# A change to a kernel

A Trainium2 kernel in raw Bass. Each change is traced through the code before it is run; then its result is given, and at the end why.

## The inputs

From the reference program:

~~~python
D_MODEL = 1024
BATCH = 1
SEQ = 256
DEPTH = 1
D_MIX = D_MODEL
HEAD_DIM = 64
D_ATTN = D_MIX // 2
D_CONV = D_MIX - D_ATTN
N_HEADS = D_ATTN // HEAD_DIM
N_KV = 2
HPG = N_HEADS // N_KV
KV_DIM = N_KV * HEAD_DIM
N_MIX_GROUPS = D_MIX // HEAD_DIM
CONV_WIDTH = 3
CMP_LEN = 32
CMP_STRIDE = 16
CMP_HIDDEN = 256
SLC_LEN = 64
N_SELECT = 16
WINDOW = 512
Q_BLOCK = 128
N_BUCKETS = 32
MAX_DISTANCE = 128
N_GROUPS = 8
EXPERTS_PER_GROUP = 8
N_EXPERTS = N_GROUPS * EXPERTS_PER_GROUP
TOP_K = 2
D_EXPERT = D_MODEL // 2
MOE_BLOCK = 128
FORCED_SCORE = 1e4
EPS = 1e-6
N_IN = D_ATTN + 6 * KV_DIM + 3 * N_HEADS + 3 * D_CONV
DEPTH_2 = 2
GRID_W = 64
CTX_LEN = 256
FOURIER_HEADS = 4
FOURIER_HEAD_DIM = D_MODEL // 8
FOURIER_WIDTH = FOURIER_HEADS * FOURIER_HEAD_DIM
N_Q_HEADS = (D_MODEL // 2) // HEAD_DIM
N_KV_HEADS = 2
GQA_GROUP = N_Q_HEADS // N_KV_HEADS
ATTN_WIDTH = N_Q_HEADS * HEAD_DIM
KV_WIDTH = N_KV_HEADS * HEAD_DIM
Q_END = FOURIER_WIDTH + ATTN_WIDTH
WINDOW_2 = 128
def setup_inputs(seed=0):
    out = dict(first_inputs(seed))
    for name, value in second_inputs(seed + 1).items():
        if name != "x":
            out[name + "_2"] = value
    return out
def setup_inputs(seed=0):
    import zlib
    import numpy as np
    out = dict(_drawn_inputs(seed))
    spreads = {}
    factors = {'b_ada': 3.81,
     'norm1_w': 5.698,
     'q_norm_w': 8.0,
     'k_norm_w': 8.0,
     'cmp_pos_k': 8.0,
     'cmp_pos_v': 3.447,
     'out_norm_w': 7.807,
     'norm2_w': 8.0,
     'b_group': 8.0,
     'b_expert': 8.0,
     'ctx_2': 3.863,
     'norm_mix_g_2': 10.471,
     'norm_ffn_g_2': 9.528,
     'attn_sink_2': 8.0,
     'ada_b_2': 2.675,
     'pool_scale_2': 5.573}
    for name, (base, spread) in spreads.items():
        noise = np.random.default_rng([zlib.crc32(name.encode()), seed]).standard_normal(out[name].shape)
        drawn = base * np.exp(spread * noise) if base else spread * noise
        out[name] = jnp.asarray(drawn.astype(out[name].dtype))
    for name, factor in factors.items():
        out[name] = (out[name] * factor).astype(out[name].dtype)
    return out
~~~

## The kernel

This version passes the check below. Parts that the changes do not touch are left out, as marked.

~~~python
import math
from contextlib import ExitStack
import numpy as np
import concourse.bass as bass
from concourse import mybir
F32 = mybir.dt.float32
F32R = mybir.dt.float32r
I32 = mybir.dt.int32
ACT = mybir.ActivationFunctionType
ALU = mybir.AluOpType
AX = mybir.AxisListType
P = 128
T = 256
NT = T // P
D = 1024
KD = D // P
HD = 64
NH = 8
NKV = 2
PAIRS = NH // NKV
EPS = 1e-6
NEG = -1.0e30
SCALE = HD ** -0.5
CMP_STRIDE, CMP_LEN = 16, 32
NC = (T - CMP_LEN) // CMP_STRIDE + 1
LPAIRS = CMP_LEN // 2
CMP_HID = 256
NB = 32
TABW = 448
C1, C0 = 384, 416
# ... lines 31 to 40 left out
NS = 6
CHUNK = 4096
# ... lines 43 to 58 left out
for _n, _w in [("cosn", 512), ("sinn", 512), ("cosd", 128), ("nsind", 128), ("pool", 2048), ("rcos", 64),
               ("rsin", 64), ("wmask", 512)]:
# ... lines 61 to 69 stand in the diff
RE = RK + 1
RM = RE + 3 * E
RL1 = RM + 6
RMO = RL1 + 12
# ... lines 74 to 77 left out
class Chain:
    def __init__(self, eng, sem):
        self.eng, self.sem, self.n, self.i = eng, sem, 0, None
# ... lines 81 to 85 left out
    def enter(self, i, per):
        self.before, self.n, self.i, self.per = self.n, 0, i, per
    def leave(self, times):
        assert self.n == self.per, (self.n, self.per)
        self.n, self.i = self.before + times * self.per, None
def build(nc, A, out):
    with ExitStack() as ctx:
# ... lines 93 to 100 left out
        sem = lambda n: ctx.enter_context(nc.semaphore(n))
# ... lines 102 to 108 left out
        modrow = sb("modrow", [P, 3 * 1536])
# ... lines 110 to 121 left out
        ps = ctx.enter_context(nc.psum_tensor("ps", [P, 8, 512], F32))
        epsc = small[:, 0:1]
# ... lines 124 to 127 left out
        SS = small[:, 24:48]
        RS = small[:, 48:72]
        nM = small[:, 72:84].rearrange("p (h b i) -> p h b i", h=2, b=3)
        SM = small[:, 84:96].rearrange("p (h b i) -> p h b i", h=2, b=3)
        CO = small[:, 96:108].rearrange("p (h b i) -> p h b i", h=2, b=3)
        sd24 = small[:, 112:136]
        G3 = small[:, 136:184].rearrange("p (h b i) -> p h b i", h=8, b=3)
        sd2 = small[:, 184:186]
        def C(n):
            return con[:, CON[n][0]:CON[n][1]]
        def V(n):
            return vec[:, VEC[n][0]:VEC[n][1]]
        ident, ones, tri = C("ident"), C("ones"), C("tri")
# ... lines 141 to 147 left out
        ksv = take(512).rearrange("p (t n) -> p t n", t=NT)
        kwg = take(560).rearrange("p (t n) -> p t n", t=NT)
        kTs, kTw = take(256), take(256)
        zone = take(3104)
        bT = zone[:, 0:1024].rearrange("p (f t) -> p f t", f=4)
        cT = zone[:, 1024:2048].rearrange("p (f t) -> p f t", f=4)
        vT = zone[:, 2048:2048 + 4 * 258].rearrange("p (f t) -> p f t", f=4)
        L = zone[:, 0:4 * TABW].rearrange("p (a n) -> p a n", a=4)
        PTs = zone[:, 1792:2816].rearrange("p (h n) -> p h n", h=2)
        hTf = hT[:, :, :].rearrange("p k t -> p (k t)")
        PTw = hTf[:, 0:768].rearrange("p (h n) -> p h n", h=2)
        qT = hTf[:, 768:1024]
        qn = hTf[:, 1024:1280].rearrange("p (t h d) -> p t h d", t=2, h=2)
        xnf = xn[:, :, :].rearrange("p t d -> p (t d)")
        sq = xnf[:, 0:1024]
        attn = xnf[:, 0:1024].rearrange("p (i h d) -> p i h d", i=2, h=NH)
        Ot = xnf[:, 1024:1792].rearrange("p (h b i d) -> p h b i d", h=2, b=3, i=2)
        kvT2 = xnf[:, 1024:2048].rearrange("p (v g t) -> p v g t", v=2, g=2)
        blk = take(2 * LPAIRS * 2 * NC).rearrange("p (v m g n) -> p v m g n", v=2, m=LPAIRS, g=2)
        hidS = xnf[:, 1024:1536]
        hidT = xnf[:, 1536:1664].rearrange("p (v n) -> p v n", v=4)
        kcn = xnf[:, 1664:1792]
        vc = take(256).rearrange("p (i g d) -> p i g d", i=2, g=2)
        kcT = take(16)
        tab = take(NH * TABW).rearrange("p (h n) -> p h n", h=NH)
# ... lines 173 to 230 left out
        loaded = [sem(f"ring_loaded{s}") for s in range(NS)]
        ring_used = sem("ring_used")
        con_in, x_in, bias_in, bias2_in, tab_in, misc_in, btab_out, out_done = map(
            sem, ["con_in", "x_in", "bias_in", "bias2_in", "tab_in", "misc_in", "btab_out", "out_done"])
        zeroed, cond_ready = sem("zeroed"), sem("cond_ready")
        chainD, chainD2, chainA = sem("chain_dve"), sem("chain_dve2"), sem("chain_act")
# ... lines 237 to 243 stand in the diff
                  "kc_ready"])
        tabr_mm, tabr_ev = sem("tabr_mm"), sem("tabr_ev")
        head_ss, head_sd, k_n, k_tr, k_ready = map(sem, ["head_ss", "head_sd", "k_n", "k_tr", "k_ready"])
        q_normed = sem("q_normed")
        a_qn, a_qtr, a_qT, a_s, a_w, a_M, a_E, a_T, a_P, a_O, a_done = map(
            sem, ["a_qn", "a_qtr", "a_qT", "a_s", "a_w", "a_M", "a_E", "a_T", "a_P", "a_O", "a_done"])
        at_n, at_tr, at_mix = map(sem, ["at_n", "at_tr", "at_mix"])
        g_mm, g_ev = sem("g_mm"), sem("g_ev")
# ... lines 252 to 270 left out
        first, later = Signals("first"), Signals("later")
        ov_loaded = [sem(f"ov_loaded{s}") for s in range(NS)]
        ov_used = sem("ov_used")
        first.loaded, first.used, first.before = loaded, ring_used, NS + RE
        later.loaded, later.used, later.before = ov_loaded, ov_used, NS
        def chunk_slot(n):
            return ring[:, n % NS, :]
        def done(eng, n, i=None):
            eng.wait_ge(ring_used, NS + n + 1 if i is None else i * NS + (NS + n + 1))
# ... lines 280 to 283 left out
        def _(sp):
            def load(n, src, w, i=None, per=NS):
                sp.wait_ge(ring_used, n + 1 if i is None else i * per + (n + 1))
                sp.dma_start(chunk_slot(n)[:, 0:w], src).then_inc(loaded[n % NS], 16)
            sp.dma_start(con[:, :], A["con"]).then_inc(con_in, 16)
            sp.dma_start(vec[:, :], A["vec"]).then_inc(con_in, 16)
            sp.dma_start(x[:, :, :], A["x"].rearrange("(t p) d -> p t d", p=P)).then_inc(x_in, 16)
            span = lambda w, a, b: (w[:, KD * a:KD * b], KD * (b - a))
            front = {n: (A["w_ada"][c], CHUNK) for c, n in enumerate(RA)}
            front.update({n: span(A["w_in"], IN_CUTS[c], IN_CUTS[c + 1]) for c, n in enumerate(RW)})
# ... lines 294 to 305 stand in the diff
            def quad_loads(i):
                for n in range(UNITS):
                    first.units(sp, i, n - NS + 1)
                    src = A[("w1", "w3", "w2")[n // 4]][bass.ds(i, 1), n % 4].rearrange("q p n -> p (q n)")
                    sp.dma_start(chunk_slot(RE + n), src).then_inc(loaded[(RE + n) % NS], 16)
# ... lines 311 to 322 left out
            sp.wait_ge(ov_ready, 1)
            nov = sp.value_load(ovi[0:1, 2 * OVR:2 * OVR + 1], min_val=0, max_val=NOV)
            with sp.If(nov > 0):
                sp.wait_ge(ring_used, NS + RE + 3 * E)
                with sp.Fori(0, OVR // QD) as i:
                    overflow_loads(i)
                sp.wait_ge(ov_used, NS + 3 * OVR)
# ... lines 330 to 336 stand in the diff
                g = NF * l + c
                s, v = g % 2, 16 * (g // 2 + 1)
                if g < 2:
                    sp.wait_ge(ring_used, NS + (RMO - 3, RMO + 1)[g])
                else:
                    sp.wait_ge(f_h, 2 * g - 2 if i is None else i * 4 + (2 * g - 2))
                part = lambda w: (w[l][c] if i is None else
                                  w[l][bass.ds(i * 2 + c, 1)].rearrange("c p n -> p (c n)"))
                sp.dma_start(w13[s], part(A["f13"])).then_inc(w13_in[s], 16)
# ... lines 346 to 371 left out
        def _(act):
# ... lines 373 to 393 left out
            def norm_out(u, b0):
                act.wait_ge(nrm_tr, u + 1)
                act.wait_ge(mod_ready, u + 1 + (u > 3))
                for k in range(KD // 2, KD):
                    last = nc.scalar.activation(hT[:, k, :], ps[:, b0 + k // 2, (k % 2) * T:(k % 2 + 1) * T], ACT.Identity,
                                                scale=Acol[:, k:k + 1], bias=Bcol[:, k:k + 1])
# ... lines 400 to 408 left out
            for h in range(NH):
                src = btab[h, 127:127 + P * 383].rearrange("(p w) -> p w", w=383)[:, 0:256]
                act.dma_start(tab[:, h, 0:256], src).then_inc(tab_in, 16)
            act.dma_start(cw2[:, 0, :, :].rearrange("p j n -> p (j n)"), A["cmp_k_w2"]).then_inc(misc_in, 16)
            act.dma_start(cw2[:, 1, :, :].rearrange("p j n -> p (j n)"), A["cmp_v_w2"]).then_inc(misc_in, 16)
            act.dma_start(wr.rearrange("p k n -> p (k n)"), A["wr"]).then_inc(misc_in, 16)
            act.dma_start(brB[:, :], A["br"].partition_broadcast(P)).then_inc(misc_in, 16)
            act.wait_ge(zeroed, 6)
# ... lines 417 to 480 stand in the diff
            act.wait_ge(at_mix, 1)
            act.dma_start(conb, A["conb"]).then_inc(block2_in, 16)
            act.dma_start(sinkB, A["sink"].partition_broadcast(P)).then_inc(block2_in, 16)
            act.wait_ge(context_in, 16)
            for t in range(NT):
                last = nc.scalar.activation(xnf[:, 1024:2048], ctx_in[:, t, :], ACT.Square, accum_out=cssc[:, t:t + 1])
                link(last)
            nc.scalar.activation(cexc, cssc, ACT.Sqrt, scale=1.0 / D, bias=epsc).then_inc(cx_sd, 1)
            act.wait_ge(cx_tr, 1)
            act.wait_ge(cx_mod, 1)
            for k in range(KD):
                last = nc.scalar.activation(ctxT[:, k, :], ps[:, k // 2, (k % 2) * T:(k % 2 + 1) * T], ACT.Identity,
                                            scale=AcolC[:, k:k + 1], bias=BcolC[:, k:k + 1])
# ... lines 494 to 536 left out
            def queries2(i, u):
                if u:
                    act.wait_ge(b_qtr, i * 2 + 1)
                one = bass.ds(i * 2 + u, 1)
# ... lines 541 to 593 left out
        def _(dve):
            link = Chain(dve, chainD)
            tt, ts, stt = nc.vector.tensor_tensor, nc.vector.tensor_scalar, nc.vector.scalar_tensor_tensor
# ... lines 597 to 609 left out
            def high_w(n, w):
                dve.wait_ge(ring_used, n + 2)
                dve.wait_ge(loaded[n % NS], 16 * (n // NS + 1))
                high(ringR[:, (n + 1) % NS, 0:KD * w], chunk_slot(n)[:, 0:KD * w]).then_inc(loaded[(n + 1) % NS], 16)
            def low_w(n, w):
                dve.wait_ge(loaded[(n + 1) % NS], 16 * ((n + 1) // NS + 1))
                low(ringR[:, n % NS, 0:KD * w], chunk_slot(n)[:, 0:KD * w], ringR[:, (n + 1) % NS, 0:KD * w]
                    ).then_inc(w_low, 1)
            def split_w(n, w):
                high_w(n, w)
                low_w(n, w)
# ... lines 621 to 639 left out
            def ada_round(r, bank):
                done(dve, RA[4 * r + 3])
                m = modrow[:, r * 512:(r + 1) * 512]
                tt(m, ps[:, bank, :], m, ALU.add).then_inc(ada_ev, 1)
            norm(0)
            dve.wait_ge(bias_in, 16)
            ada_round(0, 0)
            columns(0, 0, 4, 2, 1)
            dve.wait_ge(col_ev, 1)
# ... lines 649 to 659 stand in the diff
                for g in range(2):
# ... lines 661 to 663 left out
            last.then_inc(win_dve, 1)
            dve.wait_ge(win_dve, 1)
            for v in range(2):
                pos = V("posk" if v == 0 else "posv")
                for g in range(2):
                    for half in range(2):
                        src = kvT2[:, v, g, 16 * half:16 * half + 240].rearrange("p (n m) -> p m n", m=16)[:, 0:16:2, :]
# ... lines 671 to 703 stand in the diff
            link(last)
            for j in (1, 0):
                for f in range(4):
# ... lines 707 to 799 stand in the diff
            at3 = attn.rearrange("p j h d -> p (j h) d")
# ... lines 801 to 807 stand in the diff
            for j in range(4):
                last = ts(mixT[:, j, :], ps[:, 2 + j // 2, (j % 2) * T:(j % 2 + 1) * T], V("outn")[:, j:j + 1], None, ALU.mult)
            last.then_inc(at_mix, 1)
            nc.vector.memset(Ye, 0.0).then_inc(acc_zero, 1)
            stt(AcolC, ctxcol[:, 8:16], 1.0, V("nmix0"), ALU.add, ALU.mult)
# ... lines 813 to 1118 left out
        def _(pe):
            mm, tr = nc.tensor.matmul, nc.tensor.transpose
# ... lines 1121 to 1123 left out
            def ada_chunk(n, bank, s, cset, i=None):
                arrived(n, i)
                w = ring_view(n, KD)
                for k in range(KD):
                    for j in range(4):
                        last = mm(ps[32 * j:32 * j + 32, bank + s // 4, (s % 4) * P:(s % 4 + 1) * P], cond[:, cset, k, :],
                                  w[:, k, j * P:(j + 1) * P], start=(k == 0), stop=(k == KD - 1))
                last.then_inc(ring_used, 1)
# ... lines 1132 to 1166 left out
            def product(o, h, w, h_first, split):
                for n, (a, b) in enumerate(((0, 0), (1, 0), (0, 1))):
                    if split and n:
                        pe.wait_ge(*split[n - 1])
                    for k in range(KD):
                        ops = (h[a](k), w[b](k))
                        last = mm(o, *(ops if h_first else ops[::-1]), start=(n == 0 and k == 0),
                                  stop=(n == 2 and k == KD - 1))
# ... lines 1175 to 1181 stand in the diff
                for t in range(NT):
# ... lines 1183 to 1188 stand in the diff
                wH, wL = parts_of(n, w)
                for f in range(tiles):
                    c = slice(f * P, (f + 1) * P)
                    last = product(ps[:, b0 + f // 2, (f % 2) * T:(f % 2 + 1) * T],
                                   (lambda k: hh[:, k, :], lambda k: hl[:, k, :]),
# ... lines 1194 to 1259 stand in the diff
                        mm(ps[:, b0 + h, 0:256], qT[r, P:T], kT[r, :], start=True, stop=True)
                        last = mm(ps[:, b0 + h, 256:384], qT[r, 0:P], kT[r, 0:P], start=True, stop=True)
                        if b == 0:
# ... lines 1263 to 1270 stand in the diff
                            last = tr(ps[:, b0 + h, c * P:(c + 1) * P], L[:, 2 * b + h, c * P:(c + 1) * P], ident)
# ... lines 1272 to 1280 stand in the diff
                        mm(o(0, ii), PTs[0:47, h, 384:512], vc[0:47, ii, h, :], start=True, stop=True)
                    for b, (PT, kv) in enumerate(((PTs, ksv), (PTw, kwg))):
                        vv = [kv[:, t, P + h * HD:P + (h + 1) * HD] for t in range(NT)]
                        mm(o(1 + b, 0), PT[:, h, 0:P], vv[0], start=True, stop=False)
# ... lines 1285 to 1310 stand in the diff
            def project_out(n0, src, b0, ks, first, tiles=(0, 1), parts=(0, 1)):
# ... lines 1312 to 1645 left out
    kn = a["k_norm_w"][0]
# ... lines 1647 to 1679 left out
    A = {k: nc.dram_tensor(f"in_{k}", v.shape, F32, kind="ExternalInput").ap() for k, v in arrays.items()}
# ... lines 1681 to 1684 left out
~~~

## The check

Each version is built for the chip and then run in the instruction-level simulator with its race detector on. The run must end, and the outputs must be finite and agree with the reference within bounds. A version can fail by a data race, a semaphore race, a deadlock, NaN or inf, wrong values, a read of memory that it has not written, or a refusal by the build. The simulator fills memory that was never written with NaN and refuses most reads of bytes that still belong to an earlier tile.

## Change 1, to the kernel above

~~~diff
--- before.py
+++ after.py
@@ -61,9 +61,9 @@
     CONB[_n] = (_at, _at + _w)
     _at += _w
 NCONB = _at
-RA = (0, 1, 2, 3, 12, 13, 14, 15, 20, 21, 24, 25)
-RW = (4, 6, 8, 10, 16, 18)
-RC = 22
+RA = (0, 1, 2, 3, 6, 7, 10, 11, 16, 17, 20, 21)
+RW = (24, 4, 22, 8, 14, 18)
+RC = 12
 RL0 = 26
 RO = RL0 + 12
 RK = RO + 2
@@ -237,7 +237,7 @@
         ada_ev, col_tr, col_ev = map(sem, ["ada_ev", "col_tr", "col_ev"])
         nrm_sq, nrm_xn, nrm_tr, nrm_hT = map(sem, ["nrm_sq", "nrm_xn", "nrm_tr", "nrm_hT"])
         x_new, mod_ready = sem("x_new"), sem("mod_ready")
-        win_act, win_dve = map(sem, ["win_act", "win_dve"])
+        win_act, win_dve, q_first = map(sem, ["win_act", "win_dve", "q_first"])
         cv_sq, cv_sum, cv_sd, cv_y, cv_mix = map(sem, ["cv_sq", "cv_sum", "cv_sd", "cv_y", "cv_mix"])
         blk_ready, hid_act, hidT_tr, hidT_ev, kc_mm, kc_n, kc_tr, kc_ready = map(
             sem, ["blk_ready", "hid_act", "hidT_tr", "hidT_ev", "kc_mm", "kc_n", "kc_tr",
@@ -294,12 +294,8 @@
             front.update({RC: (A["cmp_k_w1"], CHUNK), RC + 1: (A["cmp_v_w1"], CHUNK)})
             for n in sorted(front):
                 load(n, *front[n])
-            def ada_loads(l, n):
-                with sp.Fori(0, 2) as i:
-                    for s in range(NS):
-                        one = A["ada_w_2"][bass.ds(i * NS + (l * 12 + s), 1)]
-                        load(n + s, one.rearrange("c p n -> p (c n)"), CHUNK, i)
-            ada_loads(0, RL0)
+            for c in range(12):
+                load(RL0 + c, A["ada_w_2"][c], CHUNK)
             for c in range(2):
                 load(RO + c, A["w_out"][c], CHUNK)
             load(RK, *span(A["mix_in"], MIX_CUTS[2], MIX_CUTS[3]))
@@ -330,7 +326,10 @@
             sp.end_ifs()
             for c in range(3):
                 load(RM + 2 * c, *span(A["mix_in"], MIX_CUTS[c], MIX_CUTS[c + 1]))
-            ada_loads(1, RL1)
+            with sp.Fori(0, 2) as i:
+                for c in range(NS):
+                    one = A["ada_w_2"][bass.ds(i * NS + (12 + c), 1)]
+                    load(RL1 + c, one.rearrange("c p n -> p (c n)"), CHUNK, i)
             for c in range(2):
                 load(RMO + c, A["mix_out"][c], CHUNK)
             def ffn_step(l, c, i=None):
@@ -417,64 +416,69 @@
             for l in range(1, 3):
                 act.dma_start(modrow[0:P:32, l * 1536:(l + 1) * 1536], A["adab"][l]).then_inc(bias2_in, 16)
             act.dma_start(modrow[1:P:32, 1536:3072], A["adab"][1]).then_inc(bias2_in, 16)
-            done(act, RW[0])
-            for t in range(NT):
-                last = nc.scalar.activation(q[:, t, :], ps[:, t, :], ACT.Copy)
-            last.then_inc(win_act, 1)
             done(act, RW[1])
             nc.scalar.activation(ksv, ps[:, 3, :].rearrange("p (t n) -> p t n", t=NT), ACT.Copy).then_inc(win_act, 1)
+            done(act, RW[3])
+            nc.scalar.activation(bT, ps[:, 0:2, :].rearrange("p b (f t) -> p (b f) t", f=2), ACT.Copy).then_inc(win_act, 1)
+            done(act, RC + 1)
+            nc.scalar.activation(hidS[0:30, :], ps[0:30, 7, :], ACT.Silu).then_inc(hid_act, 1)
+            done(act, RW[4])
+            nc.scalar.activation(cT, ps[:, 4:6, :].rearrange("p b (f t) -> p (b f) t", f=2), ACT.Copy).then_inc(win_act, 1)
+            act.wait_ge(head_ss, 1)
+            nc.scalar.activation(sd24[0:NC, 0:2], SS[0:NC, 0:2], ACT.Sqrt, scale=1.0 / HD,
+                                 bias=epsc[0:NC]).then_inc(head_sd, 1)
+            act.wait_ge(cv_y, 1)
+            nc.scalar.activation(sq.rearrange("p (f t) -> p f t", f=4), cT, ACT.Square).then_inc(cv_sq, 1)
             done(act, RW[2])
             for t in range(NT):
-                last = nc.scalar.activation(kwg[:, t, :], ps[:, 4 + t, 0:280], ACT.Copy)
-            link(last)
+                last = nc.scalar.activation(kwg[:, t, :], ps[:, 2 + t, 0:280], ACT.Copy)
+            last.then_inc(win_act, 1)
+            act.wait_ge(cv_sum, 1)
+            nc.scalar.activation(sq, ps[:, 0:2, :].rearrange("p b n -> p (b n)"), ACT.Sqrt, scale=1.0 / HD,
+                                 bias=epsc).then_inc(cv_sd, 1)
+            act.wait_ge(head_ss, 2)
+            nc.scalar.activation(sd24[:, 16:24], SS[:, 16:24], ACT.Sqrt, scale=1.0 / HD, bias=epsc).then_inc(head_sd, 1)
+            for t in range(NT):
+                if t == 0:
+                    act.wait_ge(q_first, 1)
+                else:
+                    done(act, RW[0])
+                nc.scalar.activation(q[:, t, :], ps[:, 4 + t, :], ACT.Copy).then_inc(win_act, 1)
+                act.wait_ge(head_ss, 3 + t)
+                nc.scalar.activation(sd24[:, 8 * t:8 * t + 8], SS[:, 8 * t:8 * t + 8], ACT.Sqrt, scale=1.0 / HD,
+                                     bias=epsc).then_inc(head_sd, 1)
+            q5 = q.rearrange("p t (h i d) -> p t h i d", h=2, d=HD)
+            def queries(u):
+                if u:
+                    act.wait_ge(a_qtr, u)
+                nc.scalar.activation(qn, q5[:, :, :, u:u + 1, :].rearrange("p t h i d -> p t h (i d)"), ACT.Copy
+                                     ).then_inc(a_qn, 1)
+            act.wait_ge(q_normed, 1)
+            queries(0)
+            act.wait_ge(win_act, 4)
             for t in range(NT):
                 last = nc.scalar.activation(
                     G3[:, :, :, 1 - t], kwg[:, t, 256:280].rearrange("p (h b) -> p h b", b=3), ACT.Sigmoid)
             last.then_inc(win_act, 1)
-            done(act, RW[3])
-            nc.scalar.activation(bT, ps[:, 6:8, :].rearrange("p b (f t) -> p (b f) t", f=2), ACT.Copy).then_inc(win_act, 1)
-            done(act, RW[4])
-            nc.scalar.activation(cT, ps[:, 0:2, :].rearrange("p b (f t) -> p (b f) t", f=2), ACT.Copy).then_inc(win_act, 1)
-            act.wait_ge(head_ss, 1)
-            nc.scalar.activation(sd24, SS, ACT.Sqrt, scale=1.0 / HD, bias=epsc).then_inc(head_sd, 1)
-            act.wait_ge(cv_y, 1)
-            nc.scalar.activation(sq.rearrange("p (f t) -> p f t", f=4), cT, ACT.Square).then_inc(cv_sq, 1)
-            act.wait_ge(cv_sum, 1)
-            nc.scalar.activation(sq, ps[:, 0:2, :].rearrange("p b n -> p (b n)"), ACT.Sqrt, scale=1.0 / HD,
-                                 bias=epsc).then_inc(cv_sd, 1)
-            done(act, RC + 1)
-            nc.scalar.activation(hidS[0:30, :], ps[0:30, 4, :], ACT.Silu).then_inc(hid_act, 1)
-            act.wait_ge(head_ss, 2)
-            nc.scalar.activation(sd24[0:NC, 0:2], SS[0:NC, 0:2], ACT.Sqrt, scale=1.0 / HD,
-                                 bias=epsc[0:NC]).then_inc(head_sd, 1)
-            q5 = q.rearrange("p t (h i d) -> p t h i d", h=2, d=HD)
-            def queries(i, u):
-                if u:
-                    act.wait_ge(a_qtr, i * 2 + 1)
-                one = bass.ds(i * 2 + u, 1)
-                nc.scalar.activation(qn, q5[:, :, :, one, :].rearrange("p t h i d -> p t h (i d)"), ACT.Copy
-                                     ).then_inc(a_qn, 1)
-            act.wait_ge(q_normed, 1)
-            with act.Fori(0, PAIRS // 2) as i:
-                queries(i, 0)
-                queries(i, 1)
-                for u in range(2):
-                    act.wait_ge(a_M, i * 2 + (u + 1))
-                    for a in range(4):
-                        h, b = a % 2, 1 + a // 2
-                        for ii, (lo, hi) in enumerate([(0, 256), (256, 384)]):
-                            nc.scalar.activation(L[:, a, lo:hi], L[:, a, lo:hi], ACT.Exp, bias=nM[:, h, b, ii:ii + 1],
-                                                 accum_out=SM[:, h, b, ii:ii + 1])
-                    for h in range(2):
-                        for ii, lo in enumerate([C1, C0]):
-                            last = nc.scalar.activation(L[:, h, lo:lo + NC], L[:, h, lo:lo + NC], ACT.Exp,
-                                                        bias=nM[:, h, 0, ii:ii + 1], accum_out=SM[:, h, 0, ii:ii + 1])
-                    last.then_inc(a_E, 1)
-                    act.wait_ge(a_T, i * 4 + (2 * u + 2))
-                    nc.scalar.activation(PTw, ps[:, 4:6, 0:384], ACT.Copy).then_inc(a_P, 1)
+            for u in range(PAIRS):
+                if u + 1 < PAIRS:
+                    queries(u + 1)
+                act.wait_ge(a_M, u + 1)
+                for a in range(4):
+                    h, b = a % 2, 1 + a // 2
+                    for ii, (lo, hi) in enumerate([(0, 256), (256, 384)]):
+                        nc.scalar.activation(L[:, a, lo:hi], L[:, a, lo:hi], ACT.Exp, bias=nM[:, h, b, ii:ii + 1],
+                                             accum_out=SM[:, h, b, ii:ii + 1])
+                for h in range(2):
+                    for ii, lo in enumerate([C1, C0]):
+                        last = nc.scalar.activation(L[:, h, lo:lo + NC], L[:, h, lo:lo + NC], ACT.Exp,
+                                                    bias=nM[:, h, 0, ii:ii + 1], accum_out=SM[:, h, 0, ii:ii + 1])
+                last.then_inc(a_E, 1)
+                act.wait_ge(a_T, 2 * u + 2)
+                nc.scalar.activation(PTw, ps[:, 4:6, 0:384], ACT.Copy).then_inc(a_P, 1)
             act.wait_ge(a_done, PAIRS)
             act.dma_start(ctx_in, A["ctx"].rearrange("(t p) d -> p t d", p=P)).then_inc(context_in, 16)
-            act.wait_ge(head_ss, 3)
+            act.wait_ge(head_ss, 5)
             nc.scalar.activation(sd24[:, 0:16], SS[:, 0:16], ACT.Sqrt, scale=1.0 / HD, bias=epsc).then_inc(head_sd, 1)
             act.wait_ge(g_mm, 1)
             nc.scalar.activation(gB[:, :], ps[:, 0:2, :].rearrange("p b n -> p (b n)"), ACT.Copy).then_inc(g_ev, 1)
@@ -649,11 +653,9 @@
             modulation(modcol[:, 0, :], V("norm1"))
             norm_out(0, 4)
             high_h(1, 2)
-            high_w(RW[0], 512)
+            high_w(RW[1], 512)
             low_h(1)
-            low_w(RW[0], 512)
-            split_w(RW[1], 512)
-            split_w(RW[2], 280)
+            low_w(RW[1], 512)
             split_w(RW[3], 512)
             done(dve, RW[1])
             for v in range(2):
@@ -671,33 +673,48 @@
                         last = tt(blk[:, v, 8 * half:8 * half + 8, g, :], src,
                                   pos[:, 8 * half:8 * half + 8].unsqueeze(2).to_broadcast([P, 8, NC]), ALU.add)
             last.then_inc(blk_ready, 1)
+            def head_squares(n, kk):
+                k4 = kk[:, :, 0:P]
+                s4 = xnf[:, 1792:2048]
+                link(tt(s4.rearrange("p (t n) -> p t n", t=NT), k4, k4, ALU.mult))
+                link(nc.vector.tensor_reduce(SS[:, 16 + 4 * n:20 + 4 * n], s4.rearrange("p (h d) -> p h d", d=HD), AX.X,
+                                             ALU.add))
+            dve.wait_ge(win_act, 1)
+            dve.wait_ge(blk_ready, 1)
+            head_squares(0, ksv)
+            split_w(RW[4], 512)
+            ada_round(1, 6)
+            dve.wait_ge(tab_in, 32 + 16 * NH)
+            link(tt(tab[:, :, 0:256], tab[:, :, 0:256], C("cmask").unsqueeze(1).to_broadcast([P, NH, 256]), ALU.add))
+            nc.vector.tensor_copy(tab[:, :, 256:384], tab[:, :, 128:256])
+            nc.vector.memset(tab[:, :, C0 + 7:C0 + NC], NEG)
+            nc.vector.tensor_copy(tab[:, :, C0:C0 + 7], tab[:, :, 159:256:16])
+            link(nc.vector.tensor_copy(tab[:, :, C1:C1 + NC], tab[:, :, 31:256:16]))
+            split_w(RW[5], 512)
+            dve.wait_ge(hidT_tr, 1)
+            nc.vector.tensor_copy(hidT[:, :, 0:30], ps[:, 7, 384:512].rearrange("p (v n) -> p v n", v=4)[:, :, 0:30]
+                                  ).then_inc(hidT_ev, 1)
+            dve.wait_ge(kc_mm, 1)
+            kc = ps[0:NC, 7, 0:128]
+            dve.wait_ge(zeroed, 5)
+            nc.vector.tensor_copy(vc[0:NC, 0, :, :], ps[0:NC, 7, 128:256].rearrange("p (g d) -> p g d", g=2))
+            nc.vector.tensor_copy(vc[32:32 + NC, 1, :, :], ps[32:32 + NC, 7, 128:256].rearrange("p (g d) -> p g d", g=2))
+            link(nc.vector.tensor_copy(kcn[0:NC, :], kc))
+            link(tt(hidS[0:NC, 0:128], kcn[0:NC, :], kcn[0:NC, :], ALU.mult))
+            nc.vector.tensor_reduce(SS[0:NC, 0:2], hidS[0:NC, 0:128].rearrange("p (g d) -> p g d", g=2), AX.X,
+                                    ALU.add).then_inc(head_ss, 1)
+            dve.wait_ge(head_sd, 1)
+            link(nc.vector.reciprocal(sd24[0:NC, 2:4], sd24[0:NC, 0:2]))
+            tt(kcn[0:NC, :].rearrange("p (g d) -> p g d", g=2), kcn[0:NC, :].rearrange("p (g d) -> p g d", g=2),
+               sd24[0:NC, 2:4].unsqueeze(2).to_broadcast([NC, 2, HD]), ALU.mult).then_inc(kc_n, 1)
+            split_w(RW[2], 280)
+            kn = V("kn")
+            dve.wait_ge(kc_tr, 1)
+            ts(kcT[:, 0:NC], ps[:, 7, 256:256 + NC], kn[:, 0:1], None, ALU.mult).then_inc(kc_ready, 1)
+            done(dve, RW[5])
             dve.wait_ge(win_act, 3)
-            qh = q.rearrange("p t (h d) -> p (t h) d", d=HD)
-            sq3 = sq.rearrange("p (h d) -> p h d", d=HD)
-            link(tt(sq3, qh, qh, ALU.mult))
-            link(nc.vector.tensor_reduce(SS[:, 0:16], sq3, AX.X, ALU.add))
-            for n, kk in enumerate((ksv, kwg)):
-                k4 = kk[:, :, 0:P]
-                s4 = sq[:, 0:256].rearrange("p (t n) -> p t n", t=2)
-                link(tt(s4, k4, k4, ALU.mult))
-                link(nc.vector.tensor_reduce(SS[:, 16 + 4 * n:20 + 4 * n], sq3[:, 0:4, :], AX.X, ALU.add))
-            dve.sem_inc(head_ss, 1)
-            split_w(RW[4], 512)
-            ada_round(1, 4)
-            split_w(RW[5], 512)
-            dve.wait_ge(head_sd, 1)
-            link(nc.vector.reciprocal(RS, sd24))
-            for n, kk in enumerate((ksv, kwg)):
-                for t in range(NT):
-                    k3 = kk[:, t, 0:P].rearrange("p (g d) -> p g d", g=2)
-                    r = RS[:, 16 + 4 * n + 2 * t:18 + 4 * n + 2 * t].unsqueeze(2).to_broadcast([P, 2, HD])
-                    last = tt(k3, k3, r, ALU.mult)
-            last.then_inc(k_n, 1)
-            tt(qh, qh, RS[:, 0:16].unsqueeze(2).to_broadcast([P, 16, HD]), ALU.mult).then_inc(q_normed, 1)
-            done(dve, RW[5])
-            dve.wait_ge(win_act, 5)
             dve.wait_ge(zeroed, 3)
-            link(tt(vT[:, :, 2:258], ps[:, 2:4, :].rearrange("p b (f t) -> p (b f) t", f=2), cT, ALU.mult))
+            link(tt(vT[:, :, 2:258], ps[:, 0:2, :].rearrange("p b (f t) -> p (b f) t", f=2), cT, ALU.mult))
             cw = V("conv").rearrange("p (j f) -> p j f", j=3)
             for f in range(4):
                 last = ts(cT[:, f, :], vT[:, f, 2:258], cw[:, 2, f:f + 1], None, ALU.mult)
@@ -707,93 +724,99 @@
                     last = stt(cT[:, f, :], vT[:, f, j:j + T], cw[:, j, f:f + 1], cT[:, f, :], ALU.mult, ALU.add)
                 link(last)
             tt(cT, cT, bT, ALU.mult).then_inc(cv_y, 1)
-            dve.wait_ge(k_tr, 1)
-            kn = V("kn")
-            ts(kTs, ps[:, 7, 0:256], kn[:, 1:2], None, ALU.mult)
-            ts(kTw, ps[:, 7, 256:512], kn[:, 2:3], None, ALU.mult).then_inc(k_ready, 1)
+            split_w(RW[0], 512)
+            ada_round(2, 6)
+            dve.wait_ge(win_act, 4)
+            head_squares(1, kwg)
+            dve.sem_inc(head_ss, 1)
+            dve.wait_ge(head_sd, 2)
+            link(nc.vector.reciprocal(RS[:, 16:24], sd24[:, 16:24]))
+            for n, kk in enumerate((ksv, kwg)):
+                for t in range(NT):
+                    k3 = kk[:, t, 0:P].rearrange("p (g d) -> p g d", g=2)
+                    r = RS[:, 16 + 4 * n + 2 * t:18 + 4 * n + 2 * t].unsqueeze(2).to_broadcast([P, 2, HD])
+                    last = tt(k3, k3, r, ALU.mult)
+            last.then_inc(k_n, 1)
             dve.wait_ge(cv_sd, 1)
             link(nc.vector.reciprocal(sq, sq))
+            qs = xnf[:, 1024:1536].rearrange("p (h d) -> p h d", d=HD)
+            for t in range(NT):
+                qt = q[:, t, :].rearrange("p (h d) -> p h d", d=HD)
+                h8 = slice(8 * t, 8 * t + 8)
+                dve.wait_ge(win_act, 5 + t)
+                link(tt(qs, qt, qt, ALU.mult))
+                nc.vector.tensor_reduce(SS[:, h8], qs, AX.X, ALU.add).then_inc(head_ss, 1)
+                dve.wait_ge(head_sd, 3 + t)
+                link(nc.vector.reciprocal(RS[:, h8], sd24[:, h8]))
+                last = tt(qt, qt, RS[:, h8].unsqueeze(2).to_broadcast([P, 8, HD]), ALU.mult)
+            last.then_inc(q_normed, 1)
+            dve.wait_ge(k_tr, 1)
+            ts(kTs, ps[:, 2, 0:256], kn[:, 1:2], None, ALU.mult)
+            ts(kTw, ps[:, 2, 256:512], kn[:, 2:3], None, ALU.mult).then_inc(k_ready, 1)
+            done(dve, RW[0])
             for f in range(4):
                 last = stt(mixT[:, 4 + f, :], cT[:, f, :], V("outn")[:, 4 + f:5 + f], sq[:, f * T:(f + 1) * T], ALU.mult,
                            ALU.mult)
             last.then_inc(cv_mix, 1)
-            dve.wait_ge(hidT_tr, 1)
-            nc.vector.tensor_copy(hidT[:, :, 0:30], ps[:, 6, 384:512].rearrange("p (v n) -> p v n", v=4)[:, :, 0:30]
-                                  ).then_inc(hidT_ev, 1)
-            dve.wait_ge(kc_mm, 1)
-            kc = ps[0:NC, 6, 0:128]
-            dve.wait_ge(zeroed, 5)
-            nc.vector.tensor_copy(vc[0:NC, 0, :, :], ps[0:NC, 6, 128:256].rearrange("p (g d) -> p g d", g=2))
-            nc.vector.tensor_copy(vc[32:32 + NC, 1, :, :], ps[32:32 + NC, 6, 128:256].rearrange("p (g d) -> p g d", g=2))
-            link(nc.vector.tensor_copy(kcn[0:NC, :], kc))
-            link(tt(hidS[0:NC, 0:128], kcn[0:NC, :], kcn[0:NC, :], ALU.mult))
-            nc.vector.tensor_reduce(SS[0:NC, 0:2], hidS[0:NC, 0:128].rearrange("p (g d) -> p g d", g=2), AX.X,
-                                    ALU.add).then_inc(head_ss, 1)
-            dve.wait_ge(head_sd, 2)
-            link(nc.vector.reciprocal(sd24[0:NC, 2:4], sd24[0:NC, 0:2]))
-            tt(kcn[0:NC, :].rearrange("p (g d) -> p g d", g=2), kcn[0:NC, :].rearrange("p (g d) -> p g d", g=2),
-               sd24[0:NC, 2:4].unsqueeze(2).to_broadcast([NC, 2, HD]), ALU.mult).then_inc(kc_n, 1)
-            ada_round(2, 5)
-            dve.wait_ge(kc_tr, 1)
-            ts(kcT[:, 0:NC], ps[:, 6, 256:256 + NC], kn[:, 0:1], None, ALU.mult).then_inc(kc_ready, 1)
-            dve.wait_ge(tab_in, 32 + 16 * NH)
-            link(tt(tab[:, :, 0:256], tab[:, :, 0:256], C("cmask").unsqueeze(1).to_broadcast([P, NH, 256]), ALU.add))
-            nc.vector.tensor_copy(tab[:, :, 256:384], tab[:, :, 128:256])
-            nc.vector.memset(tab[:, :, C0 + 7:C0 + NC], NEG)
-            nc.vector.tensor_copy(tab[:, :, C0:C0 + 7], tab[:, :, 159:256:16])
-            nc.vector.memset(L[:, 0:2, C1 + NC:C0], 0.0)
-            link(nc.vector.tensor_copy(tab[:, :, C1:C1 + NC], tab[:, :, 31:256:16]))
+            dve.wait_ge(cv_mix, 1)
+            link(nc.vector.memset(L[:, 0:2, C1 + NC:C0], 0.0))
             tab4 = tab.rearrange("p (h i) n -> p h i n", h=2)
             G4 = G3.rearrange("p (h i) b j -> p h i (b j)", h=2)
             attn5 = attn.rearrange("p j (h i) d -> p h j i d", h=2)
             COf = CO.rearrange("p h b j -> p h (b j)")
             split = lambda ap: ap.rearrange("p h (j n) -> p h j n", j=2)[:, :, :, 0:NC]
-            def logits(i, u):
-                dve.wait_ge(a_qtr, i * 2 + (u + 1))
+            def logits(u):
+                dve.wait_ge(a_qtr, u + 1)
                 ts(qT, ps[:, 1, 256:512], V("qn"), SCALE, ALU.mult, ALU.mult).then_inc(a_qT, 1)
-                tb = tab4[:, :, bass.ds(i * 2 + u, 1), :].rearrange("p h i n -> p h (i n)")
-                dve.wait_ge(a_s, i * 2 + (u + 1))
+                tb = tab4[:, :, u, :]
+                dve.wait_ge(a_s, u + 1)
                 tt(L[:, 0:2, 0:384], ps[:, 2:4, 0:384], tb[:, :, 0:384], ALU.add)
                 tt(split(L[:, 0:2, C1:TABW]), split(ps[:, 2:4, C1:TABW]), split(tb[:, :, C1:TABW]), ALU.add)
-                dve.wait_ge(a_w, i * 2 + (u + 1))
+                dve.wait_ge(a_w, u + 1)
                 link(tt(L[:, 2:4, 0:384], ps[:, 4:6, 0:384], tb[:, :, 0:384], ALU.add))
                 Lb = L.rearrange("p (b h) n -> p h b n", b=2)
                 nc.vector.tensor_reduce(nM[:, :, 1:3, 0], Lb[:, :, :, 0:256], AX.X, ALU.max, negate=True)
                 nc.vector.tensor_reduce(nM[:, :, 1:3, 1], Lb[:, :, :, 256:384], AX.X, ALU.max, negate=True)
                 link(nc.vector.tensor_reduce(nM[:, :, 0, :], split(L[:, 0:2, C1:TABW]), AX.X, ALU.max, negate=True))
                 ts(nM[:, :, 0, :], nM[:, :, 0, :], -0.01 * NEG, None, ALU.min).then_inc(a_M, 1)
-            def probabilities(i, u):
-                dve.wait_ge(a_E, i * 2 + (u + 1))
+            def probabilities(u):
+                dve.wait_ge(a_E, u + 1)
                 link(ts(CO, SM, 1e-30, None, ALU.max))
                 link(nc.vector.reciprocal(CO, CO))
-                g = G4[:, :, bass.ds(i * 2 + u, 1), :].rearrange("p h i n -> p h (i n)")
-                link(tt(COf, COf, g, ALU.mult))
-                dve.wait_ge(a_T, i * 4 + (2 * u + 1))
+                dve.wait_ge(win_act, 7)
+                link(tt(COf, COf, G4[:, :, u, :], ALU.mult))
+                dve.wait_ge(a_T, 2 * u + 1)
                 nc.vector.tensor_copy(PTs[:, :, 0:384], ps[:, 2:4, 0:384])
                 nc.vector.tensor_copy(PTs[0:47, :, 384:512], ps[0:47, 2:4, 384:512]).then_inc(a_P, 1)
-            def combined(i, u):
-                dve.wait_ge(a_O, i * 2 + (u + 1))
+            def combined(u):
+                dve.wait_ge(a_O, u + 1)
                 link(tt(Ot.rearrange("p h b j d -> p h (b j) d"), ps[:, 6:8, 0:384].rearrange("p h (c d) -> p h c d", d=HD),
                         COf.unsqueeze(3).to_broadcast([P, 2, 6, HD]), ALU.mult))
                 link(tt(Ot[:, :, 0], Ot[:, :, 0], Ot[:, :, 1], ALU.add))
-                one = bass.ds(i * 2 + u, 1)
-                tt(attn5[:, :, :, one, :].rearrange("p h j i d -> p h j (i d)"), Ot[:, :, 0], Ot[:, :, 2], ALU.add
-                   ).then_inc(a_done, 1)
+                tt(attn5[:, :, :, u, :], Ot[:, :, 0], Ot[:, :, 2], ALU.add).then_inc(a_done, 1)
+            def ada_half(n):
+                done(dve, RL0 + NS * n + NS - 1)
+                m = modrow[:, 1536 + n * 768:1536 + (n + 1) * 768]
+                tt(m, ps[:, 0:2, :].rearrange("p b n -> p (b n)")[:, 0:768], m, ALU.add).then_inc(ada_ev, 1)
             def ada_sums(l, n, i, bank):
                 done(dve, n + NS - 1, i)
                 m = modrow[:, bass.ds(i * 768 + l * 1536, 768)]
                 tt(m, ps[:, bank:bank + 2, :].rearrange("p b n -> p (b n)")[:, 0:768], m, ALU.add).then_inc(ada_ev, 1)
             dve.wait_ge(bias2_in, 48)
-            with dve.Fori(0, PAIRS // 2) as i:
-                link.enter(i, 14)
-                logits(i, 0)
-                probabilities(i, 0)
-                logits(i, 1)
-                combined(i, 0)
-                probabilities(i, 1)
-                ada_sums(1, RL0, i, 0)
-                combined(i, 1)
-            link.leave(PAIRS // 2)
+            logits(0)
+            probabilities(0)
+            logits(1)
+            combined(0)
+            ada_half(0)
+            probabilities(1)
+            logits(2)
+            combined(1)
+            probabilities(2)
+            logits(3)
+            combined(2)
+            probabilities(3)
+            ada_half(1)
+            combined(3)
             columns(0, 4, 8, 0, 2)
             columns(1, 0, 8, 2, 3)
             dve.wait_ge(a_done, PAIRS)
@@ -801,7 +824,7 @@
             sqa = zone[:, 0:1024].rearrange("p (h d) -> p h d", d=HD)
             link(tt(sqa, at3, at3, ALU.mult))
             nc.vector.tensor_reduce(SS[:, 0:16], sqa, AX.X, ALU.add).then_inc(head_ss, 1)
-            dve.wait_ge(head_sd, 3)
+            dve.wait_ge(head_sd, 5)
             link(nc.vector.reciprocal(RS[:, 0:16], sd24[:, 0:16]))
             tt(at3, at3, RS[:, 0:16].unsqueeze(2).to_broadcast([P, 16, HD]), ALU.mult).then_inc(at_n, 1)
             dve.wait_ge(at_tr, 1)
@@ -1175,7 +1198,7 @@
                 return last
             def low_parts(use, part):
                 return ((h_split, 2 * use), (w_low, part))
-            def tokens(n, w, cols, banks, split):
+            def tokens(n, w, cols, banks, split, first=None):
                 arrived(n + 1)
                 wH, wL = parts_of(n, w)
                 c = slice(cols, cols + banks[0].shape[1])
@@ -1183,6 +1206,8 @@
                     q = slice(t * P, (t + 1) * P)
                     last = product(banks[t], (lambda k: hh[:, k, q], lambda k: hl[:, k, q]),
                                    (lambda k: wH[:, k, c], lambda k: wL[:, k, c]), True, split if t == 0 else None)
+                    if first is not None and t == 0:
+                        last.then_inc(first, 1)
                 return last
             def features(n, w, tiles, b0, split):
                 arrived(n + 1)
@@ -1194,66 +1219,71 @@
                                    (lambda k: wH[:, k, c], lambda k: wL[:, k, c]), False, split if f == 0 else None)
                 return last
             pe.wait_ge(h_split, 1)
-            tokens(RW[0], 512, 0, [ps[:, t, :] for t in range(NT)], low_parts(1, 1)).then_inc(ring_used, 2)
-            features(RW[1], 512, 2, 2, low_parts(1, 2))
+            features(RW[1], 512, 2, 2, low_parts(1, 1))
             tokens(RW[1], 512, 256, [ps[:, 3, t * 256:(t + 1) * 256] for t in range(NT)], None).then_inc(ring_used, 2)
-            tokens(RW[2], 280, 0, [ps[:, 4 + t, 0:280] for t in range(NT)], low_parts(1, 3)).then_inc(ring_used, 2)
-            features(RW[3], 512, 4, 6, low_parts(1, 4)).then_inc(ring_used, 2)
-            pe.wait_ge(win_act, 3)
-            for c in range(4):
-                ada_chunk(RA[4 + c], 4, c, 0)
-            features(RW[4], 512, 4, 0, low_parts(1, 5)).then_inc(ring_used, 2)
-            pe.wait_ge(win_dve, 1)
-            features(RW[5], 512, 4, 2, low_parts(1, 6)).then_inc(ring_used, 2)
-            ada_chunk(RA[8], 5, 0, 0)
-            pe.wait_ge(k_n, 1)
-            pe.wait_ge(win_act, 4)
-            for n, kk in enumerate((ksv, kwg)):
-                for t in range(NT):
-                    last = tr(ps[:, 7, n * T + t * P:n * T + (t + 1) * P], kk[:, t, 0:P], ident)
-            last.then_inc(k_tr, 1)
-            ada_chunk(RA[9], 5, 1, 0)
-            pe.wait_ge(cv_sq, 1)
-            for f in range(4):
-                last = mm(ps[:, f // 2, (f % 2) * T:(f % 2 + 1) * T], C("bd"), sq[:, f * T:(f + 1) * T], start=True,
-                          stop=True)
-            last.then_inc(cv_sum, 1)
+            ada_chunk(RA[4], 6, 0, 0)
+            ada_chunk(RA[5], 6, 1, 0)
+            features(RW[3], 512, 4, 0, low_parts(1, 2)).then_inc(ring_used, 2)
+            ada_chunk(RA[6], 6, 2, 0)
+            ada_chunk(RA[7], 6, 3, 0)
             pe.wait_ge(blk_ready, 1)
-            pe.wait_ge(ada_ev, 2)
             for v in range(2):
                 arrived(RC + v)
                 w = ring_view(RC + v, LPAIRS)
                 for m in range(LPAIRS):
-                    last = mm(ps[0:30, 4, v * CMP_HID:(v + 1) * CMP_HID], blk[:, v, m, :, :].rearrange("p g n -> p (g n)"),
+                    last = mm(ps[0:30, 7, v * CMP_HID:(v + 1) * CMP_HID], blk[:, v, m, :, :].rearrange("p g n -> p (g n)"),
                               w[:, m, :], start=(m == 0), stop=(m == LPAIRS - 1))
                 last.then_inc(ring_used, 1)
-            ada_chunk(RA[10], 5, 2, 0)
+            features(RW[4], 512, 4, 4, low_parts(1, 3)).then_inc(ring_used, 2)
             pe.wait_ge(hid_act, 1)
             for v in range(4):
-                last = tr(ps[:, 6, 384 + v * 32:384 + v * 32 + 30], hidS[0:30, v * P:(v + 1) * P], ident[0:30, 0:30])
+                last = tr(ps[:, 7, 384 + v * 32:384 + v * 32 + 30], hidS[0:30, v * P:(v + 1) * P], ident[0:30, 0:30])
             last.then_inc(hidT_tr, 1)
+            pe.wait_ge(ada_ev, 2)
+            ada_chunk(RA[8], 6, 0, 0)
+            ada_chunk(RA[9], 6, 1, 0)
             pe.wait_ge(hidT_ev, 1)
             pe.wait_ge(misc_in, 64)
             for v in range(2):
                 for p0 in ((0,) if v == 0 else (0, 32)):
                     for g in range(2):
                         for j in range(2):
-                            last = mm(ps[p0:p0 + NC, 6, v * P + g * HD:v * P + (g + 1) * HD],
+                            last = mm(ps[p0:p0 + NC, 7, v * P + g * HD:v * P + (g + 1) * HD],
                                       hidT[:, 2 * v + j, g * NC:(g + 1) * NC], cw2[:, v, j, :], start=(j == 0),
                                       stop=(j == 1))
             last.then_inc(kc_mm, 1)
-            ada_chunk(RA[11], 5, 3, 0)
+            pe.wait_ge(win_act, 2)
+            features(RW[5], 512, 4, 0, low_parts(1, 4)).then_inc(ring_used, 2)
             pe.wait_ge(kc_n, 1)
-            tr(ps[:, 6, 256:256 + NC], kcn[0:NC, :], ident[0:NC, 0:NC]).then_inc(kc_tr, 1)
+            tr(ps[:, 7, 256:256 + NC], kcn[0:NC, :], ident[0:NC, 0:NC]).then_inc(kc_tr, 1)
+            ada_chunk(RA[10], 6, 2, 0)
+            ada_chunk(RA[11], 6, 3, 0)
+            pe.wait_ge(win_dve, 1)
+            tokens(RW[2], 280, 0, [ps[:, 2 + t, 0:280] for t in range(NT)], low_parts(1, 5)).then_inc(ring_used, 2)
+            pe.wait_ge(cv_sq, 1)
+            for f in range(4):
+                last = mm(ps[:, f // 2, (f % 2) * T:(f % 2 + 1) * T], C("bd"), sq[:, f * T:(f + 1) * T], start=True,
+                          stop=True)
+            last.then_inc(cv_sum, 1)
+            pe.wait_ge(win_act, 3)
+            tokens(RW[0], 512, 0, [ps[:, 4 + t, :] for t in range(NT)], low_parts(1, 6), q_first).then_inc(ring_used, 2)
+            pe.wait_ge(k_n, 1)
+            for n, kk in enumerate((ksv, kwg)):
+                for t in range(NT):
+                    last = tr(ps[:, 2, n * T + t * P:n * T + (t + 1) * P], kk[:, t, 0:P], ident)
+            last.then_inc(k_tr, 1)
+            pe.wait_ge(cv_sd, 1)
+            pe.wait_ge(ada_ev, 3)
             pe.wait_ge(kc_ready, 1)
-            pe.wait_ge(k_ready, 1)
-            def queries(i, u):
-                pe.wait_ge(a_qn, i * 2 + (u + 1))
+            def queries(u):
+                pe.wait_ge(a_qn, u + 1)
                 for t in range(NT):
                     last = tr(ps[:, 1, 256 + t * P:256 + (t + 1) * P], qn[:, t, :, :].rearrange("p h d -> p (h d)"), ident)
                 last.then_inc(a_qtr, 1)
-            def scores(i, u):
-                pe.wait_ge(a_qT, i * 2 + (u + 1))
+            def scores(u):
+                pe.wait_ge(a_qT, u + 1)
+                if u:
+                    pe.wait_ge(a_P, 2 * u)
                 for b, (kT, b0) in enumerate(((kTs, 2), (kTw, 4))):
                     for h in range(2):
                         r = slice(64 * h, 64 * h + 64)
@@ -1263,8 +1293,8 @@
                             mm(ps[:, b0 + h, C1:C1 + NC], qT[r, P:T], kcT[r, 0:NC], start=True, stop=True)
                             last = mm(ps[:, b0 + h, C0:C0 + NC], qT[r, 0:P], kcT[r, 0:NC], start=True, stop=True)
                     last.then_inc((a_s, a_w)[b], 1)
-            def transposes(i, u):
-                pe.wait_ge(a_E, i * 2 + (u + 1))
+            def transposes(u):
+                pe.wait_ge(a_E, u + 1)
                 for b, b0 in enumerate((2, 4)):
                     for h in range(2):
                         for c in range(3):
@@ -1272,9 +1302,10 @@
                         if b == 0:
                             last = tr(ps[0:47, b0 + h, 384:512], L[:, h, C1:C1 + 47], ident)
                     last.then_inc(a_T, 1)
-            def values(i, u):
+            def values(u):
+                pe.wait_ge(a_P, 2 * u + 2)
                 if u:
-                    pe.wait_ge(a_done, i * 2 + 1)
+                    pe.wait_ge(a_done, u)
                 for h in range(2):
                     o = lambda b, ii: ps[:, 6 + h, (2 * b + ii) * HD:(2 * b + ii + 1) * HD]
                     for ii in range(2):
@@ -1285,26 +1316,26 @@
                         mm(o(1 + b, 0), PT[:, h, P:2 * P], vv[1], start=False, stop=True)
                         last = mm(o(1 + b, 1), PT[:, h, 2 * P:3 * P], vv[0], start=True, stop=True)
                 last.then_inc(a_O, 1)
-            pe.wait_ge(cv_sd, 1)
-            with pe.Fori(0, PAIRS // 2) as i:
-                ada = lambda s: ada_chunk(RL0 + s, 0, s, 1, i)
-                pe.wait_ge(ada_ev, i + 3)
-                queries(i, 0)
-                ada(0)
-                scores(i, 0)
-                ada(1)
-                ada(2)
-                transposes(i, 0)
-                queries(i, 1)
-                ada(3)
-                pe.wait_ge(a_P, i * 4 + 2)
-                scores(i, 1)
-                values(i, 0)
-                ada(4)
-                transposes(i, 1)
-                ada(5)
-                pe.wait_ge(a_P, i * 4 + 4)
-                values(i, 1)
+            ada = lambda n: ada_chunk(RL0 + n, 0, n % NS, 1)
+            ada(0)
+            ada(1)
+            pe.wait_ge(k_ready, 1)
+            for u in range(PAIRS):
+                if u == 0:
+                    queries(0)
+                scores(u)
+                if u:
+                    values(u - 1)
+                ada(2 + 2 * u)
+                ada(3 + 2 * u)
+                transposes(u)
+                if u == 1:
+                    pe.wait_ge(ada_ev, 4)
+                if u + 1 < PAIRS:
+                    queries(u + 1)
+            ada(10)
+            ada(11)
+            values(PAIRS - 1)
             pe.wait_ge(ada_ev, 5)
             columns(0, 4, 8, 0)
             columns(1, 0, 8, 2)
~~~

### Trace

1. The diff, hunk by hunk.
- `RA`, `RW`, `RC`: new ring numbers, same 26 units.
- New semaphore `q_first`.
- SP: first ada loop unrolled over `RL0..RL0+11`; second loop inlined.
- ACT: evacuation reordered (banks 3, 0-1, 7, 4-5, 2-3, 0-1 again, 4, 5); `win_act` now reaches 7, `head_sd` 5; attention unrolled over u=0..3.
- DVE: splits reordered; `head_squares`, per-tile q norm, `ada_half`; conv and compression moved.
- PE: `tokens` gains `first`; projections reordered; attention unrolled.

2. Ring order. PE consumes 0-3, 4/5 (`RW[1]`), 6, 7, 8/9 (`RW[3]`), 10, 11, 12, 13 (`RC`), 14/15 (`RW[4]`), 16, 17, 18/19 (`RW[5]`), 20, 21, 22/23 (`RW[2]`), 24/25 (`RW[0]`), 26 on. This is ascending, as `load` and `done` need. `done` shows that `ring_used` starts at NS=6. `high_w(8)` needs 10: units 0-3 gone. `high_w(14)` needs 16: through unit 9. `high_w(18)` needs 20: through `RC`. `high_w(22)` needs 24: through 17. `high_w(24)` needs 26: through 19. At each point DVE has already supplied the split that PE needs to get there.

3. `w_low`. DVE splits `RW` 1, 3, 4, 5, 2, 0; PE asks for parts 1, 2, 3, 4, 5, 6 in that order. Counts agree.

4. Could an early projection overwrite an unread bank? `h_split` follows the norm evacuation of banks 4-7. `RW[3]` fills 0-1, read by ACT into `bT` (`win_act` 2); `RW[5]` reuses 0-1 behind `pe.wait_ge(win_act, 2)`. `RW[4]` fills 4-5, read into `cT` (3); `RW[0]` reuses them behind `pe.wait_ge(win_act, 3)`. `RW[2]` reuses 2-3 after `win_dve` 1, and `win_act` 2 already covers `ksv`. The bd matmuls reuse 0-1 after `cv_sq`, which follows `cv_y` and so DVE's read into `vT`. Ordered.

5. Bank 6. Round 1 ends at unit 11; `ada_round(1, 6)` waits for 18 and raises `ada_ev` to 2; PE waits for 2 before `RA[8]`. Round 2 makes 3, awaited before attention, so before `values` writes bank 6.

6. Bank 7: `RC` matmuls, ACT Silu, `hid_act`, transposes, `hidT_tr`, DVE copy, `hidT_ev`, products, `kc_mm`, DVE reads, `kc_n`, transpose, `kc_tr`, `kc_ready`. Each change of engine has its wait. PE awaits `kc_ready` before attention.

7. `q_first`. It fires on the last product of t=0; ACT then reads bank 4 while PE writes bank 5. TensorE matmuls complete in program order, and the Trainium skill says different banks do not collide. The t=1 copy waits for `RW[0]`: 31, where PE moves 30 to 32. The parameter `first` shadows the signals object only inside `tokens`.

8. `head_ss`/`head_sd`. DVE raises `head_ss` for kc (1), k (2), q tiles (3, 4), attention (5). ACT waits 1, 2, 3+t, 5, and its `head_sd` steps match DVE's 1, 2, 3+t, 5. The `sem_inc` to 2 runs on the sequencer; does it outrun the reduction? `head_squares` ends with `link`, the completion chain, so no.

9. Scratch in `xnf`. `s4` is 1792:2048, free once `blk_ready` is awaited. `hidS` (1024:1536) is written after `RC`, which waits `blk_ready`. `qs` reuses 1024:1536 after the kc work. `sq` 0:1024 is written by ACT Square; k squares no longer use it. Reusing `qs` for t=1 follows `head_sd` 3, after the first reduction. No overlap is live.

10. Does the late `RW[0]` suffer from earlier writes into hT storage? `qn` is in `hTf`, but `queries(0)` waits `q_normed`, which needs q tile 1, hence `done(act, RW[0])`. `mixT` is written after `done(dve, RW[0])`. Where `hh` and `hl` live is left out; apart from `kcT`, the buffers now written before `RW[0]` were already written before the last projection in the old order. This leaves residual doubt only.

11. Circular wait in the front? DVE at `head_sd` 1 needs ACT past `cT`, which needs `RW[4]`, already split. DVE at `win_act` 4 needs `RW[2]`, already split. ACT at `cv_sum` needs PE past `RW[2]` and `cv_sq`; both come. DVE at `win_act` 5 needs `RW[0]`, split earlier. DVE at `k_tr` needs PE past `RW[0]` and `k_n`, both earlier. PE at `cv_sd` and `k_ready` is then served. It moves.

12. Attention, u=0. `queries(0)`, `scores(0)` after `a_qT` 1, ada 2 and 3, `transposes(0)` after `a_E` 1, `queries(1)`. ACT issues `queries(1)` first on `a_qtr` 1, so `qn` has been read. u=1: `scores(1)` waits `a_qT` 2 and `a_P` 2, then `values(0)`, ada 4, 5 in bank 1. u=3: `scores(3)` waits `a_P` 6; `values(2)` waits `a_done` 2; then ada 8, 9, `transposes(3)`, 10, 11, `values(3)` on `a_P` 8 and `a_done` 3.

13. Bank 1 is shared by ada sums (0:256) and q transposes (256:512). Can ada 4/5 meet DVE's `qT` read? `scores(1)` has waited `a_qT` 2. Can `queries(2)` meet `ada_half(0)`? `if u == 1: pe.wait_ge(ada_ev, 4)` stands between. DVE reaches that half after `combined(0)`, fed by the already issued `values(0)`. Chunks 10/11 follow `a_qT` 4.

14. `a_P` is raised by ACT and DVE, but neither can raise a second for u+1 before PE's `scores(u+1)`, which waits for both; values 2u are unambiguous. `PTs` and `PTw` are rewritten after `a_T` of u, issued behind `values(u-1)` on PE. `CO` is read by `combined(u-1)` before `probabilities(u)` rewrites it on DVE.

15. `G3`: `kwg` is awaited with `act.wait_ge(win_act, 4)`, replacing the removed `link`; DVE waits 7 before gating. The gap memset in `L` now comes after `cv_mix`, so `bT` and `cT` are dead. `qT`, `L` and tab slices keep their shapes: `tab4[:, :, u, :]` is [P,2,448], `G4[:, :, u, :]` [P,2,6].

16. `A["ada_w_2"][c]` drops the chunk axis to the same [P, 4096]. `ada_half` slices `modrow` 1536:2304 and 2304:3072, as before. `ada_ev` still totals 5 here.

17. No fault is found. The riskiest access is the bank 1 reuse by `queries(2)` against `ada_half(0)`, closed by the `ada_ev` 4 wait; next is the split q evacuation, closed by `q_first` and separate banks. The forecast is a pass, with doubt for the unseen aliases.

Verdict before the run: it passes the check (chance of passing: 82 in 100).

### Result

The version passed the check. It also gave the right result on a Trainium2 chip.

## Why change 1 passed

A near version failed with a data race:

~~~text
PsumBankConflict: PSUM bank conflict (core 0): PE WRITE(ps) and the earlier DVE READ(ps) both use PSUM bank 1, partitions 0-31, and nothing orders them: the earlier instruction is DVE instruction #122 and engine PE is only synchronized with DVE instructions through #118.
Prior Instruction I-1414 : DVE TensorTensor wait:S[ring_used]>=38 out=[dt.float32@modrow_set+1536:[[4608, 128], [1, 768]]] in=[dt.float32@ps_set:[[4096, 128], [1, 768]], dt.float32@modrow_set+1536:[[4608, 128], [1, 768]]] op=AluOpType.add  update:S[ada_ev]++1
[cut]
~~~

From that version to this one:

~~~diff
--- before.py
+++ after.py
@@ -1327,9 +1327,9 @@
                 if u:
                     values(u - 1)
-                if u == 2:
-                    pe.wait_ge(ada_ev, 4)
                 ada(2 + 2 * u)
                 ada(3 + 2 * u)
                 transposes(u)
+                if u == 1:
+                    pe.wait_ge(ada_ev, 4)
                 if u + 1 < PAIRS:
                     queries(u + 1)
~~~

The weakest spot is PSUM bank 1. Chunks 4 and 5 of each ada group put sums in its columns 0:256; `queries(u)` transposes into 256:512. `ada_half(0)` reads banks 0 and 1 through 768 columns, so it shares bank 1 with `queries(2)`, though not the same columns. The message decides the rule: two engines on one bank and partitions need an order. The Trainium skill agrees: disjoint columns of one bank × quadrant still collide.

In the passing version `if u == 1: pe.wait_ge(ada_ev, 4)` stands after `transposes(u)` and before `queries(u + 1)`, so DVE's read is over before `queries(2)` writes. It cannot deadlock there: `values(0)`, which `combined(0)` needs, is already issued.

The near version waited at `u == 2`, after `queries(2)` had been issued. Its message names a PE write to bank 1 against the DVE add that waits `ring_used` >= 38 (6 + 31 + 1, chunk `RL0 + 5`) and writes `modrow` at 1536: `ada_half(0)`. The PE instruction is not named; `queries(2)` is the likely one, since the moved wait now covers it. The old loop waited `ada_ev` at `i + 3` before its first queries.

The trace in hindsight. The forecast was right. Step 13 decided it: it asked whether `queries(2)` can meet `ada_half(0)` and closed it with the `ada_ev` 4 wait.

Step 10 is false at "the buffers now written before `RW[0]` were already written before the last projection in the old order". The old last projection was `RW[5]`; `vT` waited for `done(dve, RW[5])`, and `hidS`, `hidT`, `kcn` and `vc` followed the `RC` products, issued after `RW[5]`. So several more than `kcT` moved ahead.

Step 10's doubt over `hh` and `hl` rested on left-out lines; the pass settles it for this run. Step 8's `link` and step 4's `h_split` also rest on left-out definitions.

To carry over. When an unrolled or pipelined loop issues the next trip's PSUM write early, check that the wait guarding another engine's read of that whole bank comes before the early write, even if the columns differ.
